# A change to a kernel

A Trainium2 kernel in Tile. Each change is traced through the code before it is run; then its result is given, and at the end why.

## The inputs

From the reference program:

~~~python
D_MODEL = 1024
BATCH = 1
SEQ = 256
DEPTH = 1
D_MIX = D_MODEL
D_CONV = D_MIX // 2
CONV_GROUPS = 8
D_GLA = D_MIX - D_CONV
GLA_HEADS = 4
HEAD_V = D_GLA // GLA_HEADS
HEAD_K = HEAD_V // 2
D_GLA_K = GLA_HEADS * HEAD_K
GATE_RANK = 16
GATE_NORMALIZER = 16.0
CHUNK = 64
D_FF = 2816
CONV_WIDTH = 3
EPS = 1e-6
SPLIT_SIZES = (D_CONV, D_CONV, D_CONV,
               D_GLA_K, D_GLA_K, D_GLA, D_GLA,
               GATE_RANK, GATE_RANK)
D_IN = sum(SPLIT_SIZES)
DEPTH_2 = 2
HEAD_DIM = 64
N_HEADS_TOTAL = D_MODEL // HEAD_DIM
N_HEADS_FOX = N_HEADS_TOTAL // 2
N_HEADS_SB = N_HEADS_TOTAL - N_HEADS_FOX
N_HEADS_SWA = N_HEADS_TOTAL
N_KV_SWA = max(1, N_HEADS_SWA // 8)
WINDOW = 128
Q_BLOCK = 128
ROPE_THETA = 500000.0
ROPE_DIM = HEAD_DIM // 4
D_FF_2 = ((8 * D_MODEL // 3 + 127) // 128) * 128
N_EXPERTS = 8
TOP_K = 2
D_FF_EXPERT = 7 * D_MODEL // 2
D_PLE = 256
LN_EPS = 1e-5
N_EVEN = (DEPTH_2 + 1) // 2
N_ODD = DEPTH_2 // 2
DEEPNORM_ALPHA = (2.0 * DEPTH_2) ** 0.25
def setup_inputs(seed=0):
    out = dict(first_inputs(seed))
    for name, value in second_inputs(seed + 1).items():
        if name != "x":
            out[name + "_2"] = value
    return out
def setup_inputs(seed=0):
    import zlib
    import numpy as np
    out = dict(_drawn_inputs(seed))
    spreads = {}
    factors = {'gate_bias_fwd': 3.655, 'gate_bias_bwd': 3.135, 'c_sinks_2': 7.821, 'router_b_2': 6.476}
    for name, (base, spread) in spreads.items():
        noise = np.random.default_rng([zlib.crc32(name.encode()), seed]).standard_normal(out[name].shape)
        drawn = base * np.exp(spread * noise) if base else spread * noise
        out[name] = jnp.asarray(drawn.astype(out[name].dtype))
    for name, factor in factors.items():
        out[name] = (out[name] * factor).astype(out[name].dtype)
    return out
~~~

## The kernel

This version passes the check below. Parts that the changes do not touch are left out, as marked.

~~~python
from contextlib import ExitStack
import numpy as np
import concourse.bass as bass
import concourse.tile as tile
from concourse import mybir
from concourse._compat import with_exitstack
F32 = mybir.dt.float32
F32R = mybir.dt.float32r
I32 = mybir.dt.int32
AF = mybir.ActivationFunctionType
ALU = mybir.AluOpType
AX = mybir.AxisListType
PSUM = bass.MemoryType.PSUM
P = 128
T = 256
D = 1024
NB = D // P
# ... lines 18 to 26 left out
class Cols:
    def __init__(self):
        self.n = 0
        self.at = {}
    def add(self, name, n):
        self.at[name] = (self.n, self.n + n)
# ... lines 33 to 42 left out
for _p, _l in (
# ... lines 44 to 47 left out
    ("moe", (("iota", 128), ("before", 64))),
# ... lines 49 to 56 left out
def _const_arrays():
# ... lines 58 to 63 left out
    same = (j // 64) == (i // 64)
# ... lines 65 to 68 left out
    put("before", (np.arange(8)[None, :] < np.arange(8)[:, None]).reshape(1, 64))
# ... lines 70 to 126 left out
def _pack_inputs(x):
# ... lines 128 to 159 left out
    return {
# ... lines 161 to 168 left out
                                     [(1024, 1536)], [(0, 512)], [(2560, 3072)]]),
        "w_out": _pack(a["w_out"][0], _units(0, 1024)),
        "w_up": _pack(a["w_up"][0], ff),
        "w_down": _pack(a["w_down"][0], _units(0, 1024)),
        "ab_in": _pack(a["ab_w_in_2"][0], [[(1024, 1536)], [(0, 512)], [(512, 1024)],
                                           [(1544, 2056)], [(2056, 2568)], [(2568, 3080)]]),
        "ab_out": _pack(a["ab_w_out_2"][0], _units(0, 1024)),
        "ffn_gu": _pack(a["ffn_w_gate_up_2"][0], ff),
        "ffn_dn": _pack(a["ffn_w_down_2"][0], _units(0, 1024)),
        "c_qkv": _pack(a["c_w_qkv_2"][0], [[(1024, 1280)], [(0, 512)], [(512, 1024)]]),
        "c_out": _pack(a["c_w_out_2"][0], _units(0, 1024)),
        "ple_g": pe, "ple_p": pp,
        "moe_gu": moe_gu, "moe_dn": moe_dn,
    }
DUMP = None
@with_exitstack
# ... lines 185 to 191 stand in the diff
    st = ctx.enter_context(tc.tile_pool(name="st", bufs=2))
    gbctx = tc.tile_pool(name="gb", bufs=1, side="right")
    gbp = gbctx.__enter__()
    tctx = tc.tile_pool(name="tmp", bufs=3, side="right")
    tmp = tctx.__enter__()
    mmp = ctx.enter_context(tc.tile_pool(name="mmp", bufs=4, space=PSUM))
    atp = ctx.enter_context(tc.tile_pool(name="atp", bufs=4, space=PSUM))
    def dump(name, ap):
        if DUMP is not None and name in DUMP:
            nc.gpsimd.dma_start(DUMP[name], ap)
    def bank(name="at"):
        return atp.tile([P, 512], F32, name=name, tag="at")
    X = fix.tile([P, 2, D], F32, name="X")
    gb = gbp.tile([P, 2, D], F32, name="gb")
    ictx = tc.tile_pool(name="inp", bufs=1)
    inp = ictx.__enter__()
    yctx = tc.tile_pool(name="yp", bufs=1, side="right")
    yp = yctx.__enter__()
    xt = yp.tile([P, NB, T], F32, name="xt", tag="y2_h")
    cut = SMALL.at["w_fa"][0]
    small1 = tmp.tile([P, cut], F32, name="small1", bufs=1)
    small2 = fix.tile([P, SMALL.n - cut], F32, name="small2")
    cparts = {}
    def load_const(part, pool, eng=nc.scalar):
        a, b = CONST_PARTS[part]
        t = pool.tile([P, b - a], F32, name="cst_" + part)
        eng.dma_start(t, A["const"][:, a:b])
# ... lines 219 to 231 left out
    def SM(name, k=None):
        a, b = SMALL.at[name]
        src, o = (small1, 0) if b <= cut else (small2, cut)
        return src[:, a - o:b - o] if k is None else src[:, a - o + k:a - o + k + 1]
    def load_masks(pool, names, eng=nc.scalar):
        a, b = MASK.at[names[0]][0], MASK.at[names[-1]][1]
        t = pool.tile([P, b - a], I32, name="msk")
        eng.dma_start(t, A["mask"][:, a:b])
        return {n: t[:, MASK.at[n][0] - a:MASK.at[n][1] - a] for n in names}
    queue = [("w_in", g) for g in range(12)] + [("w_out", g) for g in (0, 2, 1, 3)]
    queue += [("w_up", g) for g in range(22)] + [("w_down", g) for g in range(12)]
    queue += [("ab_in", g) for g in range(12)] + [("ab_out", g) for g in (0, 2, 1, 3)]
    queue += [("ffn_gu", g) for g in range(22)] + [("ffn_dn", g) for g in range(12)]
    queue += [("ple_p", 0)] + [("ple_g", g) for g in range(4)]
    queue += [("c_qkv", g) for g in range(5)] + [("c_out", g) for g in (0, 2, 1, 3)]
    moe_queue = []
    for half in range(2):
        blocks = [(e, j) for e in range(4 * half, 4 * half + 4) for j in range(7)]
        for up, down in zip(blocks + [None], [None] + blocks):
            if up is not None:
                moe_queue += [("moe_gu", up[0] * 28 + 4 * up[1] + g) for g in range(4)]
            if down is not None:
                moe_queue += [("moe_dn", down[0] * 14 + 2 * down[1] + g) for g in range(2)]
    queue += moe_queue[:6] + [("rep", 6)] + moe_queue[6:]
# ... lines 256 to 264 stand in the diff
                    self.halves += [(i, 0)] if kg in short else [(i, 0), (i, 1)]
            self.first = {}
            for n, (i, h) in enumerate(self.halves):
                self.first.setdefault(i, n)
            self.parts, self.done, self.whole = [], 0, 0
            self.hold = len(queue)
            self.pools = [(pool, depth)]
            self.turn = None
            self.cap = len(queue)
            self.stop = len(self.halves)
            self.fine = set()
            self.aside = set()
        def pool_of(self, i):
            if self.turn is None or i < self.turn:
                return 0
            i = (i - self.turn) % (MORE + 1 + RAW + LATE)
            return 1 if i < MORE else 3 if i == MORE else 0 if i < MORE + 1 + RAW else 2
        def load(self):
            while len(self.raws) < self.cap:
                i = len(self.raws)
                n = self.pool_of(i)
                pool, bufs = self.pools[n]
# ... lines 287 to 289 left out
                used.append(i)
                key, g = self.q[i]
                raw = pool.tile([P, GW], F32R if key == "room_r" else F32, name="raw")
                w = GW // 2 if (key, g) in short else GW
                if key == "rep":
                    load_gb(g, 2, raw.rearrange("p (n d) -> p n d", n=2))
                elif key not in ("room", "room_r"):
                    self.eng.dma_start(raw[:, :w], A[key][g][:, :w])
                self.raws.append(raw)
        def other(self, item):
# ... lines 300 to 306 stand in the diff
                hi = hlp.tile([P, GW // 2], F32R, name="wh")
                lo = hlp.tile([P, GW // 2], F32R, name="wl")
                step = GW // 8 if i in self.fine else GW // 2
                for c in range(0, GW // 2, step):
                    raw = self.raws[i][:, h * GW // 2 + c:h * GW // 2 + c + step]
                    S.activation(hi[:, c:c + step], raw, AF.Copy)
                    if n in self.aside:
                        nc.gpsimd.tensor_tensor(lo[:, c:c + step], raw, hi[:, c:c + step], op=ALU.subtract)
                    else:
                        keep(V.tensor_tensor(lo[:, c:c + step], raw, hi[:, c:c + step], op=ALU.subtract))
                self.parts.append((hi, lo))
                if n + 1 == len(self.halves) or self.halves[n + 1][0] != i:
                    self.whole = i + 1
                self.load()
        def take(self, key):
            while self.q[self.at][0] in ("rep", "room", "room_r"):
                self.at += 1
            assert self.q[self.at][0] == key, (self.q[self.at], key)
            self.at += 1
            return Granule(self, self.first[self.at - 1])
    class Granule:
# ... lines 328 to 334 stand in the diff
            self.s.done += 1
    ordered = [False]
    def keep(ins):
        return tc.keep_in_program_order(ins) if ordered[0] else ins
    main = Stream(queue, rawp, RAW)
    for n, key in enumerate(queue[1:], 1):
        if queue[n - 1][0] != key[0] and queue[n - 1][0] in ASIDE and queue[n - 1][0] != "moe":
            main.aside |= {main.first[n] + i for i in ASIDE[queue[n - 1][0]]}
    main.fine |= {0, 1}
    main.aside |= {main.first[queue.index(("ple_p", 1))] + i for i in ASIDE["moe"]}
    stream = [main]
    def granule(key):
        return stream[0].take(key)
# ... lines 348 to 351 left out
    class Parts:
        def __init__(self, h, l):
            self.h, self.l = h, l
    class Split:
        def __init__(self, pool, n, name, tag=None):
            if isinstance(tag, tuple):
                self.h, self.l = (pool.tile([P, n, T], F32R, name=name, tag=t) for t in tag)
                return
            if tag is not None:
                both = pool.tile([P, n, 2, T], F32R, name=name, tag=tag)
                self.h, self.l = both[:, :, 0], both[:, :, 1]
                return
            self.h = pool.tile([P, n, T], F32R, name=name + "_h")
            self.l = pool.tile([P, n, T], F32R, name=name + "_l")
        def put(self, k, src, n=1, parts=slice(0, P)):
            dst_h, dst_l = self.h[parts, k:k + n], self.l[parts, k:k + n]
# ... lines 368 to 370 left out
    def flush():
        while put_off:
# ... lines 373 to 385 left out
    def _part(g, banks, a, k0, nk, kb, n, evac):
        nm = n // P
        per = GW // 2 // n
        for half in range(0, nk, per):
            hi, lo = g.get(half // per)
            for m in range(nm):
                for k in range(half, min(nk, half + per)):
                    c = (k - half) * n + m * P
# ... lines 394 to 397 left out
                if m == nm - 1:
                    g.free(half // per)
                if m % 2 == 1 or m == nm - 1:
                    flush_once()
                    if k0 + half + per >= kb:
                        evac(m // 2, banks[m // 2])
                    yield
    def _tok(gs, a, kb, evac):
        for tt in range(2):
            ts_ = slice(tt * P, tt * P + P)
            for g, banks, k0, nk, u in gs:
                for half in range(0, nk, 2):
                    hi, lo = g.get(half // 2)
                    for k in range(half, half + 2):
                        w = slice((k - half) * 512, (k - half) * 512 + 512)
                        mm3(banks[tt], a.h[:, k0 + k, ts_], a.l[:, k0 + k, ts_], hi[:, w], lo[:, w],
                            start=(k0 + k == 0), stop=(k0 + k == kb - 1))
                    if tt == 1:
                        g.free(half // 2)
                    flush_once()
                    if k0 + half + 2 == kb:
                        evac(u, tt, banks[tt])
                    yield
    def proj_tok(key, kb, a, evac, u=0, pair=None):
# ... lines 422 to 424 left out
        while i < n:
# ... lines 426 to 435 left out
        yield from _tok([(granule(key), banks[u], 4, 4, u) for u in range(2)], a, NB, evac)
    def run(*gens):
        for g in gens:
            for _ in g:
                pass
    class Fill:
        def __init__(self, *gens):
            self.gens = list(gens)
        def step(self, n=1):
            while n and self.gens:
                try:
                    next(self.gens[0])
# ... lines 448 to 450 left out
        def drain(self):
            run(*self.gens)
# ... lines 453 to 466 left out
    def rsqrt(v, n, which, name, scale=1.0, while_=None):
# ... lines 468 to 470 left out
        if while_ is not None:
# ... lines 472 to 480 left out
    class Sums:
        def __init__(self, total):
            self.ps = bank()
            self.n, self.total = 0, total
# ... lines 485 to 498 left out
    def turn_in(tt, then, halves=(0, 1)):
        for h in halves:
            def turn(h=h):
                ps = atp.tile([P, 4, P], F32, name="xT", tag="at")
                for i in range(4):
                    TE.transpose(ps[:, i], X[:, tt, (4 * h + i) * P:(4 * h + i + 1) * P], ident)
# ... lines 505 to 514 left out
    class PreNorm:
        def __init__(self, gname, pool):
            self.g = gname
            self.a = Split(pool, NB, "a")
            self.ss = st.tile([P, 2], F32, name="pn_ss")
            self.s2 = st.tile([P, 2, 2], F32, name="pn_s2")
# ... lines 521 to 529 left out
        def square(self, tt):
            for u in range(2):
                junk = tmp.tile([P, 512], F32, name="sq", tag="sq2", bufs=2)
                S.activation(junk, X[:, tt, u * 512:u * 512 + 512], AF.Square, accum_out=self.s2[:, tt, u:u + 1])
            if tt == 1:
                V.tensor_tensor(self.ss, self.s2[:, :, 0], self.s2[:, :, 1], op=ALU.add)
        def factor(self, pool, v, scale, between=None):
            r = rsqrt(v, 2, 0, "rms", scale)
            if between is not None:
# ... lines 539 to 543 left out
    def post_rms(row, pool, tag, then):
# ... lines 545 to 547 left out
        def evac(u, tt, ps):
# ... lines 549 to 552 left out
            if u == 1:
# ... lines 554 to 556 left out
                for q in range(2):
                    cs = slice(q * 512, q * 512 + 512)
                    V.scalar_tensor_tensor(X[:, tt, cs], y[:, tt, cs], r, X[:, tt, cs], op0=ALU.mult, op1=ALU.add)
# ... lines 560 to 571 left out
    main.cap = 2
    main.load()
    nc.sync.dma_start(X, A["x"].rearrange("t p d -> p t d"))
    main.cap = len(queue)
    main.load()
# ... lines 577 to 584 left out
    with tc.tile_pool(name="gla", bufs=1, side="right") as gp, tc.tile_pool(name="gla2", bufs=2, side="right") as gp2:
# ... lines 586 to 610 left out
        def evac_gb(j, ps):
            t = gp2.tile([P, 2, T], F32, name="hf2", tag="scm")
            V.tensor_tensor(t, cva[:, 2 * j:2 * j + 2], ps, op=ALU.mult)
            yb.put(2 * j, t, 2)
# ... lines 615 to 624 left out
        yb = Split(yp, NB, "y2")
# ... lines 626 to 715 left out
        def head_out(h, sm_):
# ... lines 717 to 721 left out
            for d in range(2):
                for c in range(4):
                    s = state[d][c]
                    if s is None:
# ... lines 726 to 733 left out
        for h in range(4):
            sm_ = scores(h)
            F.step(1)
            if prev is not None:
# ... lines 738 to 746 left out
    with tc.tile_pool(name="mo", bufs=1, side="right") as mo:
        pn = PreNorm("g_ffn_pre", inp)
        F = Fill(proj_cross("w_out", yb, post_rms(0, mo, "y", pn.tokens)))
        F.step(4)
        for hp in range(2):
            R = spread([rr[:, 4 * hp + i:4 * hp + i + 1] for i in range(4)])
            F.step(2)
            for r in range(2):
                h = 2 * hp + r
                t = mo.tile([P, T], F32, name="hf", bufs=2)
                V.scalar_tensor_tensor(t, oc[:, h], SM("gla_norm", 0), R[:, r * T:r * T + T],
                                       op0=ALU.mult, op1=ALU.mult)
                V.tensor_tensor(t, t, sgo[hp][:, r], op=ALU.mult)
                yb.put(4 + h, t)
        F.drain()
        dump("y1", yb.h)
    yctx.__exit__(None, None, None)
    dump("x1", X)
    a = pn.a
    hctx = tc.tile_pool(name="hid", bufs=1, side="right")
    hid = hctx.__enter__()
    h_ = Split(hid, NFF, "hid")
    with tc.tile_pool(name="cgv", bufs=2, side="right") as cgp:
        def conv_evac(j):
            got = {}
            def evac(b, ps):
                dst = cgp.tile([P, 2, T], F32, name=("cg", "cv")[b])
                for i in range(2):
                    conv(dst[:, i], ps[:, i], "conv_ffn", b * NFF + 2 * j + i, 2 * NFF)
                if b == 0:
                    act(dst, dst, AF.Silu)
                    got["g"] = dst
                else:
                    cg = got["g"]
# ... lines 781 to 783 left out
        first = [mmp.tile([P, 512], F32, name="mm") for _ in range(2)]
# ... lines 785 to 804 left out
        run(proj_tok("w_up", NB, a, evac_first, pair=0))
        R = r_R[0][1]
        for j in range(1, 11):
            def evac(b, ps, ev=conv_evac(j)):
                u = cgp.tile([P, 2, T], F32, name="cu")
                V.tensor_tensor(u, ps, over(R), op=ALU.mult)
                ev(b, u)
            run(proj("w_up", NB, a, evac))
    a = Split(inp, NB, "a")
    with tc.tile_pool(name="mo", bufs=1, side="right") as mo:
        evac = post_rms(1, mo, "y", lambda tt: split_in(a, tt))
        for u in range(2):
            run(proj_tok("w_down", NFF, h_, evac, u, pair=4 if u else None))
    hctx.__exit__(None, None, None)
    tctx.__exit__(None, None, None)
    dump("x2", X)
    class LayerNorm:
        def __init__(self, row, then, func, gb=gb):
            if row is not None:
                load_gb(row, 2)
            self.then, self.func, self.gb = then, func, gb
            self.st = st.tile([P, 2, 2, 6], F32, name="ln_st")
        def evac(self, u, tt, ps):
            xs = X[:, tt, u * 512:u * 512 + 512]
            V.scalar_tensor_tensor(xs, xs, ALPHA, ps, op0=ALU.mult, op1=ALU.add)
            self.sums(u, tt)
        def sums(self, u, tt):
            V.bn_stats(self.st[:, tt, u], X[:, tt, u * 512:u * 512 + 512])
            if u == 1:
# ... lines 834 to 844 left out
        def centre(self, tt, mv):
            for u in range(2):
                cs = slice(u * 512, u * 512 + 512)
                keep(V.scalar_tensor_tensor(X[:, tt, cs], X[:, tt, cs], mv[:, 0:1], self.gb[:, 0, cs],
                                            op0=ALU.subtract, op1=ALU.mult))
        def scale(self, tt, r):
            for u in range(2):
                cs = slice(u * 512, u * 512 + 512)
                keep(V.scalar_tensor_tensor(X[:, tt, cs], X[:, tt, cs], r, self.gb[:, 1, cs],
                                            op0=ALU.mult, op1=ALU.add))
    class Ple:
        def __init__(self, pool, p, pp):
            self.pool, self.p, self.pp = pool, p, pp
# ... lines 858 to 874 left out
        def gate(self, a, then, pieces=1):
            def evac(u, tt, ps):
                t = self.pool.tile([P, 512], F32, name="sg", tag="sg", bufs=2)
                step = 512 // pieces if (u, tt) == (1, 1) else 512
                for c in range(0, 512, step):
# ... lines 880 to 882 left out
                    V.tensor_tensor(X[:, tt, cs], X[:, tt, cs], t[:, w], op=ALU.add)
# ... lines 884 to 886 left out
    def pipelined(n, first, second, third, fill):
        held = {}
        for i in range(n + 3):
            if i < n:
                held[i] = first(i)
# ... lines 892 to 899 left out
    o_ = Split(yp, NB, "y2")
    with tc.tile_pool(name="att", bufs=1, side="right") as ap_, tc.tile_pool(name="att2", bufs=3, side="right") as aw:
# ... lines 902 to 920 left out
        run(proj_tok("ab_in", NB, a, to_tok(vt), pair=0))
        run(proj("ab_in", NB, a, to(qT, 0.125)))
# ... lines 923 to 966 left out
        def softmax_rows(ss, extra=None, mx=None):
            sm = aw.tile([P, 2], F32, name="sm")
            if mx is None:
                mx = aw.tile([P, 2], F32, name="mx")
                for i in range(2):
                    V.tensor_reduce(mx[:, i:i + 1], ss[:, spans[i]], axis=AX.X, op=ALU.max)
            nm = aw.tile([P, 2], F32, name="nm")
            if extra is None:
# ... lines 975 to 980 left out
            if extra is not None:
# ... lines 982 to 995 left out
        held = {}
        def values(v, base):
            def third(h, w):
# ... lines 999 to 1005 left out
                if r == 1:
                    for i in range(2):
                        rows = slice(i * 64, i * 64 + 64)
                        o_.put(base + blk, po[rows, i:i + 1], 1, rows)
# ... lines 1010 to 1042 left out
        def sb_weights(h, got):
            pz, sp = got
# ... lines 1045 to 1048 left out
            act(az[:, :384], pz[:, :384], AF.Exp)
            db = diag_blocks(az)
            V.tensor_tensor(db, db, msb, op=ALU.bitwise_and)
            return az
        a = Split(inp, NB, "a")
        ln = LayerNorm(2, lambda tt: split_in(a, tt), AF.Silu)
        F = Fill(proj_cross("ab_out", o_, ln.evac))
        left = [8]
        def fill():
            if left[0] > 0:
                left[0] -= 1
                F.step(1)
        pipelined(8, sb_scores, sb_weights, values(vst, 4), fill)
        F.drain()
        dump("o1", o_.h)
    yctx.__exit__(None, None, None)
    dump("x3", X)
    hctx = tc.tile_pool(name="hid", bufs=1, side="right")
    hid = hctx.__enter__()
    h_ = Split(hid, NFF, "hid")
    with tc.tile_pool(name="cgv", bufs=2, side="right") as cgp:
        u0 = hid.tile([P, 2, T], F32, name="u0")
        def evac_first(u, tt, ps):
            act(u0[:, tt], ps[:, 0:T], AF.Silu)
            V.tensor_tensor(u0[:, tt], u0[:, tt], ps[:, T:], op=ALU.mult)
            if tt == 1:
                def back():
                    pb = atp.tile([P, 2, T], F32, name="ub", tag="at")
                    for i in range(2):
                        for t in range(2):
                            TE.transpose(pb[:, i, t * P:t * P + P], u0[:, t, i * P:i * P + P], ident)
                    h_.put(0, pb, 2)
                put_off.append(back)
        run(proj_tok("ffn_gu", NB, a, evac_first, pair=0))
        for j in range(1, 11):
# ... lines 1084 to 1090 left out
            run(proj("ffn_gu", NB, a, evac))
    with tc.tile_pool(name="ple", bufs=1) as pl:
        pt = pl.tile([P, 2, T], F32, name="pt")
        nc.scalar.dma_start(pt, A["pt"][0])
        pts = Split(pl, 2, "pts")
        pts.put(0, pt, 2)
        ple = Ple(pl, pts, pl.tile([P, 2, D], F32, name="pp"))
        a = Split(inp, NB, "a")
        ln = LayerNorm(4, lambda tt: split_in(a, tt), AF.Sigmoid)
        for u in range(2):
            run(proj_tok("ffn_dn", NFF, h_, ln.evac, u, pair=4 if u else None))
        hctx.__exit__(None, None, None)
        gbctx.__exit__(None, None, None)
        hctx = tc.tile_pool(name="hid2", bufs=1, side="right")
        hid2 = hctx.__enter__()
        run(ple.side())
        dump("x4", X)
        a2 = Split(hid2, NB, "a2")
        run(ple.gate(a, lambda u, tt, cs: split_in(a2, tt, (u,))))
        flush()
    a = a2
    dump("x5", X)
    ictx.__exit__(None, None, None)
    rawx = ctx.enter_context(tc.tile_pool(name="rawx", bufs=MORE))
    rawz = ctx.enter_context(tc.tile_pool(name="rawz", bufs=1))
    main.pools += [(rawx, MORE), (None, 0), (rawz, 1)]
# ... lines 1117 to 1123 stand in the diff
    lg, place, sel8, comb, rank = (R8[n] for n in ("lg", "place", "sel8", "comb", "rank"))
    cnt = fix.tile([P, 1], F32, name="cnt")
    cnti = fix.tile([P, 1], I32, name="cnti")
    BF = mybir.dt.bfloat16
    selb = fix.tile([P, 2, 8], BF, name="selb")
    strib = fix.tile([P, P], BF, name="strib")
    onesb = fix.tile([P, P], BF, name="onesb")
    with tc.tile_pool(name="swa", bufs=1, side="right") as ap_, tc.tile_pool(name="swa2", bufs=3, side="right") as aw:
        load_const("swa", ap_)
        table(AF.Exp)
        V.tensor_copy(strib, C("stri"))
# ... lines 1135 to 1147 left out
        def evac_kv(j, ps):
            S.activation(kT[:, 0], ps[:, 0], AF.Copy)
            S.activation(vT, ps[:, 1], AF.Copy)
            def more():
# ... lines 1152 to 1161 left out
            put_off.append(more)
# ... lines 1163 to 1168 left out
        run(proj("c_qkv", NB, a, evac_kv, n=256))
        run(proj("c_qkv", NB, a, evac_q(0)))
# ... lines 1171 to 1184 left out
        def swa_values(h, w):
# ... lines 1186 to 1191 left out
            if r == 1:
                src = po[kv * 64:kv * 64 + 64]
                for i in range(2):
                    o_.put(blk, src[:, i:i + 1], 1, slice(i * 64, i * 64 + 64))
        o_ = Split(hid2, NB, "a2")
# ... lines 1197 to 1201 left out
        def router():
# ... lines 1203 to 1206 left out
            def sums():
# ... lines 1208 to 1210 left out
                V.tensor_reduce(rg, ps[:, 0:64].rearrange("p (k e) -> p e k", e=8), axis=AX.X, op=ALU.add)
                V.tensor_reduce(rb, ps[:, 64:128].rearrange("p (k e) -> p e k", e=8), axis=AX.X, op=ALU.add)
# ... lines 1213 to 1216 left out
        class RoutedNorm(LayerNorm):
            def sums(self, u, tt):
                V.bn_stats(self.st[:, tt, u], X[:, tt, u * 512:u * 512 + 512])
# ... lines 1220 to 1235 left out
            def norm(self, tt, mv, r):
                m = st.tile([P, 1], F32, name="ln_m")
                V.scalar_tensor_tensor(m, mv[:, 0:1], -1.0, r, op0=ALU.mult, op1=ALU.mult)
                for u in range(2):
                    cs = slice(u * 512, u * 512 + 512)
                    S.activation(X[:, tt, cs], X[:, tt, cs], AF.Identity, scale=r, bias=m)
# ... lines 1242 to 1247 left out
            def route(self, tt, mv, r, lp):
# ... lines 1249 to 1256 left out
                V.tensor_tensor(ge, ge, C("before").rearrange("p (a b) -> p a b", a=8), op=ALU.mult)
                V.tensor_tensor(gt, gt, ge, op=ALU.max)
                V.tensor_reduce(place[:, tt], gt, axis=AX.X, op=ALU.add)
                V.tensor_scalar(selb[:, tt], place[:, tt], 1.5, None, op0=ALU.is_lt)
                V.tensor_scalar(sel8[:, tt], place[:, tt], 1.5, None, op0=ALU.is_lt)
                if tt == 0:
                    put_off.append(lambda: ranks(0))
        first_oh = []
        def slots(oh, rk, e, tt):
            V.tensor_scalar(oh[:, tt], C("iota"), rk[:, tt, e:e + 1], sel8[:, tt, e:e + 1],
                            op0=ALU.is_equal, op1=ALU.mult)
        def new_slots():
            return st.tile([P, 2, P], F32, name="oh", bufs=1)
        def ranks(tt):
            pk = mmp.tile([P, 512], F32, name="mm")
            if tt == 0:
                TE.matmul(pk[:, 0:8], strib, selb[:, 0], start=True, stop=True)
            else:
                TE.matmul(pk[:, 0:8], onesb, selb[:, 0], start=True, stop=False)
                TE.matmul(pk[:, 0:8], strib, selb[:, 1], start=False, stop=False)
                TE.matmul(pk[:, 8:16], onesb, selb[:, 0], start=False, stop=False)
                TE.matmul(pk[:, 8:16], onesb, selb[:, 1], start=False, stop=True)
            V.tensor_copy(rank[:, tt], pk[:, 0:8])
            if tt == 0:
                first_oh.append(new_slots())
            slots(first_oh[0], rank, 0, tt)
            if tt == 1:
                V.tensor_reduce(cnt, pk[:, 8:16], axis=AX.X, op=ALU.max)
                V.tensor_copy(cnti, cnt)
        ln = RoutedNorm(None, None, AF.Exp)
        ln.lp, ln.mr = {}, {}
        F = Fill(proj("c_qkv", NB, a, evac_q(1)))
        count = [0]
        F2 = Fill(proj_cross("c_out", o_, ln.evac))
        def fill():
            count[0] += 1
            if count[0] <= 10:
                F.step(1)
                if count[0] == 10:
                    flush()
            elif count[0] > 26 and count[0] <= 34:
                F2.step(1)
        pipelined(16, swa_scores, turned, swa_values, fill)
        F2.drain()
        dump("o2", o_.h)
        flush()
    hctx.__exit__(None, None, None)
    main.pools[2] = (ctx.enter_context(tc.tile_pool(name="rawy", bufs=LATE)), LATE)
    with tc.tile_pool(name="moe", bufs=1, side="right") as mp, tc.tile_pool(name="moe2", bufs=2, side="right") as mw, \
            tc.tile_pool(name="moeh", bufs=2, side="right") as mh:
        Y = mp.tile([P, 2, D], F32, name="Y")
        def gates():
            oh1, oh2, t8 = (mp.tile([P, 2, 8], F32, name=n) for n in ("oh1", "oh2", "t8"))
            m1, m2, ga = (mp.tile([P, 2, 1], F32, name=n) for n in ("m1", "m2", "ga"))
            for oh, m, n in ((oh1, m1, 0.0), (oh2, m2, 1.0)):
                V.tensor_scalar(oh, place, n, None, op0=ALU.is_equal)
                V.tensor_tensor(t8, oh, lg, op=ALU.mult)
                V.tensor_reduce(m, t8, axis=AX.X, op=ALU.add)
            V.tensor_tensor(m2, m2, m1, op=ALU.subtract)
            tc.keep_in_program_order(act(m2, m2, AF.Exp))
            table(AF.Silu)
            V.tensor_scalar(ga, m2, 1.0, None, op0=ALU.add)
            V.reciprocal(ga, ga)
            V.tensor_tensor(m2, m2, ga, op=ALU.mult)
            V.tensor_tensor(oh1, oh1, ga.to_broadcast([P, 2, 8]), op=ALU.mult)
            V.tensor_tensor(oh2, oh2, m2.to_broadcast([P, 2, 8]), op=ALU.mult)
            V.tensor_tensor(comb, oh1, oh2, op=ALU.add)
            gain = main.other(("rep", 6)).rearrange("p (n d) -> p n d", n=2)
            for tt in range(2):
                nc.gpsimd.tensor_tensor(X[:, tt], X[:, tt], gain[:, 0], op=ALU.mult)
                nc.gpsimd.tensor_tensor(X[:, tt], X[:, tt], gain[:, 1], op=ALU.add)
            main.hold = len(queue)
        touched = []
        def gather(rk, e, wait=None, into=None):
            xg = mp.tile([P, NB, 2, P], F32R, name="xg", tag="xg") if into is None else into[0]
            def products(ps, b, tt):
                for i in range(4):
                    k = 4 * b + i
                    TE.matmul(ps[:, i], X[:, tt, k * P:k * P + P], oh[:, tt],
                              start=(tt == 0 and i == 0), stop=(tt == 1 and i == 3))
            def room():
                return atp.tile([P, 4, P], F32, name="xgp", tag="at")
            if wait is not None:
                oh = first_oh[0]
                banks = [room() for _ in range(2)]
                for b in range(2):
                    products(banks[b], b, 0)
                wait()
            else:
                oh = new_slots() if into is None else into[1]
                for tt in range(2):
                    slots(oh, rk, e, tt)
            for b in range(2):
                ks = slice(4 * b, 4 * b + 4)
                if wait is None:
                    ps = room()
                    products(ps, b, 0)
                    products(ps, b, 1)
                else:
                    products(banks[b], b, 1)
                    ps = mw.tile([P, 4, P], F32, name="v", tag="sg")
                    for i in range(4):
                        g, c = SM("ln_r_g", 4 * b + i), SM("ln_r_b", 4 * b + i)
                        if i % 2:
                            V.tensor_scalar(ps[:, i], banks[b][:, i], g, c, op0=ALU.mult, op1=ALU.add)
                        else:
                            S.activation(ps[:, i], banks[b][:, i], AF.Identity, scale=g, bias=c)
                S.activation(xg[:, ks, 0], ps, AF.Copy)
                V.tensor_tensor(xg[:, ks, 1], ps, xg[:, ks, 0], op=ALU.subtract)
                yield xg, oh
        class Expert:
            def __init__(self, e, xg, oh):
                self.e, self.xg, self.oh = e, xg, oh
                self.hts, self.py = [], []
                self.gT = mw.tile([P, T], F32R, name="gT")
                self.gs = mw.tile([P, 1], F32, name="gslot")
            def gates(self):
                e, gt_ = self.e, self.oh
# ... lines 1375 to 1386 left out
            def up(self, j, before=iter(()), soon=False):
                pg = mmp.tile([P, 512], F32, name="mm")
                pu = mmp.tile([P, 512], F32, name="mm")
                for kh in range(2):
                    if kh == 1:
                        run(before)
                    for ps in (pg, pu):
                        g = granule("moe_gu")
                        for half in range(2):
                            hi, lo = g.get(half)
                            for k in range(2):
                                kk, w = 4 * kh + 2 * half + k, slice(k * 512, k * 512 + 512)
                                mm3(ps, self.xg[:, kk, 0], self.xg[:, kk, 1], hi[:, w], lo[:, w],
                                    start=(kk == 0), stop=(kk == 7))
                            g.free(half)
                        flush_once()
                        next(before, None)
# ... lines 1404 to 1408 left out
                def turn():
# ... lines 1410 to 1412 left out
                    if soon:
                        split(pt)
                    else:
                        put_off.append(lambda: split(pt))
                def split(pt):
                    hh = mh.tile([P, 4, P], F32R, name="hh")
                    hl = mh.tile([P, 4, P], F32R, name="hl")
                    pv = pt.rearrange("p (a b) -> p a b", a=4)
                    S.activation(hh, pv, AF.Copy)
                    V.tensor_tensor(hl, pv, hh, op=ALU.subtract)
                    self.hts.append((hh, hl))
# ... lines 1424 to 1427 left out
            def down(self, j, after=iter(())):
                if not self.py:
                    self.py = [bank(), bank()]
                for q in range(2):
                    g = granule("moe_dn")
                    for half in range(2):
                        hi, lo = g.get(half)
                        kk = 2 * q + half
                        hh, hl = self.hts[j]
                        for n in range(2):
                            w = slice(n * 512, n * 512 + 512)
                            mm3(self.py[n], hh[:, kk], hl[:, kk], hi[:, w], lo[:, w],
                                start=(j == 0 and kk == 0), stop=(j == 6 and kk == 3))
                        g.free(half)
                    flush_once()
                    next(after, None)
            def finish(self, last=None):
# ... lines 1445 to 1451 left out
                def scatter(u, tt):
# ... lines 1453 to 1456 left out
                    if not touched:
                        V.scalar_tensor_tensor(Y[:, tt, cs], X[:, tt, cs], ALPHA, ps, op0=ALU.mult, op1=ALU.add)
                    else:
                        V.tensor_tensor((Y if last is None else X)[:, tt, cs], Y[:, tt, cs], ps, op=ALU.add)
                def all_at_once():
                    for tt in range(2):
                        for u in range(2):
                            scatter(u, tt)
                            last(u, tt)
                def one(n):
                    scatter(n // 2, n % 2)
                    if n < 3:
                        put_off.append(lambda: one(n + 1))
                    else:
                        touched.append(self.e)
                put_off.append(all_at_once if last is not None else lambda: one(0))
        def experts(rk, half, wait=None, end=None, start=None, into=None, more=False):
            coming = iter(()) if start is not None else gather(rk, 4 * half, wait, into)
            before = None
            for e in range(4 * half, 4 * half + 4):
                if before is None:
                    got = [next(coming) if start is None else start]
                    if wait is not None:
                        run(coming)
                ex = Expert(e, *got[0])
                ex.up(0, coming)
                if before is not None:
                    before.down(6)
                    before.finish()
                ex.gates()
                if e % 4 == 3 and end is not None:
                    end.load()
                for j in range(1, 7):
                    ex.up(j, soon=(j == 6 and e % 4 == 3))
                    if j == 6 and (e % 4 < 3 or more):
                        coming = gather(rk, e + 1, None, into)
                        got = []
                        ex.down(5, (got.append(next(coming)) for _ in range(1)))
                    else:
                        ex.down(j - 1)
                before = ex
            if end is None:
                before.down(6, coming)
                before.finish()
            else:
                before.down(6, end.split_p())
                before.finish(end.norm().sums)
            return got[0]
        put_off.append(gates)
        first = experts(rank, 0, lambda: ranks(1), more=True)
# ... lines 1507 to 1513 stand in the diff
                flush()
            run(gather(rank, 4, into=first))
        stream[0] = main
        main.cap, main.stop = len(queue), len(main.halves)
        main.load()
        class End:
            def load(self):
                self.pt = mw.tile([P, 2, T], F32, name="pt", bufs=1)
                tc.keep_in_program_order(nc.gpsimd.dma_start(self.pt, A["pt"][1]))
                self.a = None
            def split_p(self):
                pts = Split(mp, 2, "pts", "xg")
                self.ple = Ple(mw, pts, main.other(("room", 0)).rearrange("p (n d) -> p n d", n=2))
                yield
                pts.put(0, self.pt, 2)
                yield
            def norm(self):
                def split(tt):
                    if self.a is None:
                        self.a = Parts(*(main.other(("room_r", n)).rearrange("p (k t) -> p k t", k=NB) for n in range(2)))
                    split_in(self.a, tt)
                return LayerNorm(None, split, AF.Sigmoid, main.other(("rep", 8)).rearrange("p (n d) -> p n d", n=2))
        end = End()
        experts(rank, 1, end=end, start=first)
        def out_part(u, tt, cs):
            nc.sync.dma_start(out[tt, :, cs], X[:, tt, cs])
        run(end.ple.side())
        while end.a is None:
            flush_once()
        run(end.ple.gate(end.a, out_part, 2))
def kernel(**inputs):
    import concourse.bacc as _bacc
    import concourse.tile as _tile
    from concourse.bass_utils import run_bass_kernel_spmd as _run
    packed = _pack_inputs(inputs)
    nc = _bacc.Bacc("TRN2", target_bir_lowering=False, num_devices=1)
    arrays, A = {}, {}
    for name, a in packed.items():
# ... lines 1552 to 1558 left out
    got = r.results[0]["out_0_dram"]
    return np.ascontiguousarray(got).reshape(1, T, D)
~~~

## The check

Each version is built for the chip and then run in the instruction-level simulator with its race detector on. The run must end, and the outputs must be finite and agree with the reference within bounds. A version can fail by a data race, a semaphore race, a deadlock, NaN or inf, wrong values, a read of memory that it has not written, or a refusal by the build. The simulator fills memory that was never written with NaN and refuses most reads of bytes that still belong to an earlier tile. Tile gives a tile its slot at its first write; tiles of one tag take their slots in the order in which the code first writes them, while other ready work may be reordered; a deadlock over slots is found when the kernel is built. The race detector takes semaphore waits and drains, with what follows from them, as order. Queue order serves between TensorE's matmuls and transposes, except in the row-tile case below; on another engine it does not order a compute instruction's write after an earlier compute instruction's read, whatever the distance. It also counts as data races, when nothing orders them, two engines on one PSUM bank and 32-partition quadrant, reads included; two matmuls from different row tiles of one tiling mode into one bank and quadrant; and two Pool instructions in which different Q7 cores both read or both write the same 16 partitions, the cores being counted from each operand's start partition. A wait on an engine's compute instruction covers its earlier compute instructions. Most reads of SBUF or PSUM bytes last written under another tensor's name are refused, padding included.

## Change 1, to the kernel above

~~~diff
--- before.py
+++ after.py
@@ -185,7 +185,7 @@
 def block_kernel(ctx: ExitStack, tc: tile.TileContext, A: dict, out: bass.AP):
     nc = tc.nc
     V, S, TE = nc.vector, nc.scalar, nc.tensor
-    RAW, MORE, LATE, HALVES, AHEAD = 5, 8, 2, 4, 3
+    RAW, MORE, LATE, HALVES, KEPT = 5, 8, 2, 4, 2
     fix = ctx.enter_context(tc.tile_pool(name="fix", bufs=1))
     rawp = ctx.enter_context(tc.tile_pool(name="raw", bufs=RAW))
     hlp = ctx.enter_context(tc.tile_pool(name="hl", bufs=HALVES))
@@ -256,9 +256,9 @@
     queue += [("rep", 8), ("room", 0)] + [("room_r", n) for n in range(2)] + [("ple_p", 1)] + [("ple_g", g) for g in range(4, 8)]
     short = {("w_down", 5), ("w_down", 11), ("ffn_dn", 5), ("ffn_dn", 11)}
     class Stream:
-        def __init__(self, queue, pool, depth, eng=nc.sync):
+        def __init__(self, queue, pool, depth, eng=nc.sync, room=HALVES):
             self.q, self.at, self.raws, self.used = queue, 0, [], {}
-            self.eng = eng
+            self.eng, self.room = eng, room
             self.halves = []
             for i, kg in enumerate(queue):
                 if kg[0] not in ("rep", "room", "room_r"):
@@ -300,7 +300,7 @@
             self.load()
             return self.raws[self.q.index(item)]
         def split(self, upto):
-            while len(self.parts) < min(upto, self.stop) and len(self.parts) - self.done < HALVES:
+            while len(self.parts) < min(upto, self.stop) and len(self.parts) - self.done < self.room:
                 n = len(self.parts)
                 i, h = self.halves[n]
                 self.load()
@@ -328,7 +328,7 @@
         def __init__(self, stream, n):
             self.s, self.n = stream, n
         def get(self, h):
-            self.s.split(self.n + h + 1 + AHEAD)
+            self.s.split(self.n + h + self.s.room)
             return self.s.parts[self.n + h]
         def free(self, h):
             assert self.s.done == self.n + h
@@ -1117,7 +1117,7 @@
     main.turn = len(main.raws)
     main.hold = queue.index(("rep", 6))
     half = queue.index(("moe_gu", 4 * 28))
-    main.stop = main.first[half]
+    main.stop = main.first[half] + KEPT
     main.cap = next(i for i in range(half, len(queue)) if main.pool_of(i) == 3)
     load_const("moe", fix)
     R8 = {n: fix.tile([P, 2, 8], F32, name=n) for n in ("lg", "place", "sel8", "comb", "rank", "rank2")}
@@ -1507,7 +1507,7 @@
         flush()
         most = nc.values_load(cnti[0:1, 0:1], min_val=0, max_val=T)
         with tc.If(most > P):
-            stream[0] = Stream(moe_queue, *main.pools[3], eng=nc.gpsimd)
+            stream[0] = Stream(moe_queue, *main.pools[3], eng=nc.gpsimd, room=HALVES - KEPT)
             V.tensor_scalar(R8["rank2"], rank, -float(P), None, op0=ALU.add)
             for half in range(2):
                 experts(R8["rank2"], half, into=first)
~~~

### Trace

1. Hunks in order.
- Constants: `AHEAD` (3) goes and `KEPT = 2` arrives; `HALVES` stays 4.
- `Stream.__init__`: new argument `room=HALVES`, stored in `self.room`.
- `split`: the bound `< HALVES` becomes `< self.room`. It governs the tags `wh` and `wl` of pool `hl`, four slots each.
- `get`: the target `n + h + 1 + AHEAD` becomes `n + h + self.s.room`.
- `main.stop`: two halves later, so main splits two halves of the second MoE half before the `If`.
- The side stream in the `If` gets `room=HALVES - KEPT`, which is 2.

2. Names. `HALVES` is a local of `block_kernel`, assigned before the class statement, so the default value resolves to 4. `KEPT` is read in the same function. The only printed reader of `AHEAD` was `get`, now rewritten. Any use in the omitted lines cannot be seen. The default `main = Stream(queue, rawp, RAW)` has room 4, so its `get` asks for `n + h + 4`, the same number as `n + h + 1 + 3`. Main before the MoE is therefore unaltered.

3. Is the weight granule of the kept halves loaded before the `If`? `split` calls `self.load()` and then indexes `self.raws[i]`; if item `half` lay at or past `main.cap`, that index would fail.
- Queue indices: w_in 0–11, w_out 12–15, w_up 16–37, w_down 38–49, ab_in 50–61, ab_out 62–65, ffn_gu 66–87, ffn_dn 88–99, ple_p 100, ple_g 101–104, c_qkv 105–109, c_out 110–113.
- The first six MoE items are 114–119, rep is 120, and the rest start at 121.
- One MoE half has 28 blocks of 6 items, 168 items, so `half` is 114 + 168 + 1 = 283.

4. `main.turn = len(main.raws)`. At the last `get` of item 104, done equals that half L and parts reach L + 4, so item 105 is split whole and item 106 by half. `whole` is 106. With five raw slots, items up to 110 are then loaded, giving turn 111. The line that decides when a slot counts as free (287 to 289) is left out; 111 follows if it frees a slot once its item is whole. The period is 8 + 1 + 5 + 2 = 16. (283 − 111) mod 16 = 12, pool 0. The cap is the first index from 283 with remainder 8, which is 295. Items 283 to 294 lie below the cap, so item 283 is loadable. The danger case, 283 itself in pool 3, would need a turn of 99 or 115.

5. Does the extra split change which raw slots are occupied at the `If`? After both halves of 283, `whole` is 284 and `self.load()` runs again. Items 283 and 284 sit in pool 0, 285 and 286 in pool 2, 287 to 294 in pool 1; the next pool-0 item is 296, past the cap. The freed slot is not refilled before the `If`. Pool 3 (`rawz`) last held item 279, split whole before 283, so the side stream finds that buffer free of main's unread data.

6. When are the kept halves written? Let D be `main.first[283]`; stop is D + 2. Items 281 and 282 are the last `moe_dn` pair, halves D − 4 to D − 1.
- `get` of D − 4: target D, clipped by nothing; parts D.
- `get` of D − 3: target D + 1, done D − 3, parts D + 1; the new tile takes the slot of D − 4, whose matmuls are already issued.
- `get` of D − 2: target D + 2, parts D + 2.
- `get` of D − 1: target D + 3, clipped to D + 2; nothing is split.
After the last `free`, done is D and two tiles of each tag stay live. They have been written by the `S.activation` and the `V.tensor_tensor` of `split`, all issued before the `If`. Since first writes of a tag follow the code, these cannot slip behind the side stream's tiles.

7. Question: can the side stream run in two slots while main holds two?
- First trip: `get(0)` at n = 0 asks for 2, done 0; halves 0 and 1 are written into the slots left by D − 2 and D − 1. `whole` becomes 1, and the next raw may load into `rawz`.
- `free(0)` makes done 1. `get(1)` asks for 3; parts − done = 1, so half 2 is written in the slot of half 0, whose `mm3` calls are already issued.
- Middle trip k: done k, parts k + 1 become k + 2; the new tile needs only half k − 1 to be finished.
- Last trip: `min(upto, self.stop)` clips at the number of halves; nothing more is asked.
`up` and `down` both go `get(half)`, `mm3`, `g.free(half)` in strict sequence, so no consumer holds two halves. `parts[n + h]` always exists, because done equals n + h at each `get`.

8. That count relies on a slot being taken from whatever is free. A strict rotation over four slots would send the third side tile to a kept slot, whose readers come only after the `If`: a cycle. Tile's scheduler allocates from a free pool, and printed code needs that too: `self.py = [bank(), bank()]` keeps two `at` slots over all of `down(0)` to `down(6)`, while `gather` takes further `at` tiles through `room()` at `down(5)` and in the next expert's `up(0)`. Slots held out of turn are thus ordinary; no cycle follows.

9. Could the side stream be stopped by the single `rawz` buffer? Raw i + 1 waits for both halves of raw i to be split. Both `split` writes for half 2i + 1 wait for the matmuls of half 2i − 1, issued earlier on TensorE. The chain runs strictly backwards in program order.

10. After the `If`: `main.stop = len(main.halves)` and `take` returns item 283 with n = D. `get(0)` asks for D + 4, done D, parts D + 2, so the two halves of 284 are written into the two slots the side stream used, and the kept pair is returned. `assert self.s.done == self.n + h` holds with D. If the branch is not taken, the kept data is untouched; if taken, its slots were never handed out. These tiles cross the `If` just as `X`, `Y` and the loaded raws 283 to 294 do, with Tile making the waits.

11. Legality. Each split instruction keeps engine, shape and dtype: ScalarE copy to SBUF F32R, VectorE subtract in SBUF. For half D no element of `aside` applies, since the loop excludes "moe", and the later entry starts at `ple_p` 1, beyond the MoE. PSUM use is not altered; no pool grows, so no space sum is due. VectorE and ScalarE read `raws[283]`, whose bytes the sync DMA wrote under that same tile name.

12. Weighing. No definite fault stands. The riskiest new access is the TensorE read of the kept `wh`/`wl` pair after a taken `If`; it is closed by `len(self.parts) - self.done < self.room` with room 2, leaving 2 + 2 = 4 slots. Residual risks are the omitted raw-slot rule and an unseen use of `AHEAD`. The expected result is that the check is passed.

Verdict before the run: it passes the check (chance of passing: 87 in 100).

### Result

The version deadlocked.

~~~text
DeadlockException: Deadlock detected!
Tile oh_21886 (needed by I-21887, InstTensorScalarPtr from kernel.py::1266) is waiting for a slot of tag 'oh' (without tag= or offset=, a tile's tag is its name) of pool 'st' (bufs=1); all of that tag's slots are held by oh_12111.
Tile wh_12251 (needed by I-12230, BassTileConditionalBlock from kernel.py::1509) is waiting for a slot of tag 'wh' (without tag= or offset=, a tile's tag is its name) of pool 'hl' (bufs=4); only 2 of that tag's slots are held (by wh_12155, wh_12176), but this control-flow block can't start until as many are free as its body uses.
Tile raw_20934 (needed by I-20935, InstDMACopy from kernel.py::297) is waiting for a slot of tag 'raw' (without tag= or offset=, a tile's tag is its name) of pool 'raw' (bufs=5); all of that tag's slots are held by raw_11793, raw_20914, raw_20916, raw_20918, raw_20920.
Tile raw_20956 (needed by I-20957, InstDMACopy from kernel.py::297) is waiting for a slot of tag 'raw' (without tag= or offset=, a tile's tag is its name) of pool 'rawy' (bufs=2); all of that tag's slots are held by raw_11817, raw_11846.
Tile raw_21000 (needed by I-21001, InstDMACopy from kernel.py::297) is waiting for a slot of tag 'raw' (without tag= or offset=, a tile's tag is its name) of pool 'rawx' (bufs=8); all of that tag's slots are held by raw_11872, raw_11894, raw_11916, raw_11939, raw_11963, raw_11992, raw_12018, raw_12040.
If the tiles on a line above must be live at the same time, raise bufs= for their tag or give some of them another tag.
  line 1556, in kernel: with _tile.TileContext(nc) as tc:
~~~

## Trying a fix

The decisive line concerns the conditional block at 1509: `wh_12251`, tag `wh`, pool `hl`, bufs 4. Two slots are held, by `wh_12155` and `wh_12176`, and the block needs as many free slots as its body uses. `main.stop = main.first[half] + KEPT` leaves exactly those two tiles live; `TE` reads them only after the `If`. The side stream's `room` of 2 limits how far `split` runs ahead in code, but its many tiles draw on the same four-slot tag, so the block likely reserves more than two. It waits for the kept pair, which waits for it. The `oh`, `raw`, `rawy` and `rawx` lines concern later work behind the block. A repair can give the body a tag that no kept tile occupies, within four slots. Choosing the tag in `split`, the only printed allocator of these tiles, does that and keeps the early split.

~~~diff
--- before.py
+++ after.py
@@ -305,6 +305,7 @@
                 i, h = self.halves[n]
                 self.load()
-                hi = hlp.tile([P, GW // 2], F32R, name="wh")
-                lo = hlp.tile([P, GW // 2], F32R, name="wl")
+                bank_ = "b" if self.room < HALVES or n // KEPT % 2 else "a"
+                hi = hlp.tile([P, GW // 2], F32R, name="wh", tag="wh" + bank_, bufs=KEPT)
+                lo = hlp.tile([P, GW // 2], F32R, name="wl", tag="wl" + bank_, bufs=KEPT)
                 step = GW // 8 if i in self.fine else GW // 2
                 for c in range(0, GW // 2, step):
~~~

Before item 283 lie 282 weight items, four of them short, so the kept halves are 560 and 561. Both get tag `a`; the body uses only `b`, whose two slots held 558 and 559, read before the `If`. Main alternates pairs, so half n still follows n - 4 into its slot, and the total remains four slots per kind. The risk is a further reservation or ordering fault that the first deadlock hid; nothing printed points to one. Chance of passing: 85 in 100.

The patched version passed the check.

The run confirms that the kept pair and the block no longer compete for one tag; the patched version was not run on a chip. The patch cures the fault for the check and gives up nothing of the change: both halves are still split early, in four slots per kind. It rests on the kept pair, 560 and 561, falling in tag `a`; another queue length could break that. No other printed place needs mending.

## Why change 1 failed

The rule that decides the case is in the message: a control-flow block "can't start until as many are free as its body uses", and that count is not printed. `room=HALVES - KEPT` bounds only `len(self.parts) - self.done` while the code is traced; here it did not bring the count down to the two slots left. Before the change, `main.stop = main.first[half]` left no split half live at the `If`, so all four slots could be free for the body.

On a chip. The build stops while the instructions are being ordered, so no program exists and nothing reaches a chip.

The trace in hindsight. Step 8 went wrong. It asked whether slots rotate or come "from whatever is free", and closed with "no cycle follows". It never asked when the block itself may start. Its evidence, `self.py = [bank(), bank()]`, concerns slots held between ordinary instructions, not across a `tc.If`. Step 7's count of live halves is right, and the patched version runs the body in two slots per kind; but it and step 12 took the Python bound for a reservation, hence "2 + 2 = 4".

Step 10 wrongly compared the kept pair with `X`, `Y` and raws 283 to 294. Raw 283 does not even cross the `If`: this change splits both its halves before it, so its last read comes earlier. The body takes no new slot from the tags of those in their pools: the side stream loads from `main.pools[3]`, that is `rawz`. It does take new slots of `wh` and `wl`.

What would have shown it: the `If` is scheduled as one unit, and its experts split through the same `hlp`. The patched version makes the side stream's limit of two a limit of the tag itself, which is what those steps had assumed. The queue arithmetic of steps 3 to 5 recounts correctly on its assumed turn of 111.

To carry over. When a change keeps tiles that the body does not use live across a Tile `If`, check each tag from which the body takes new slots: the free slots must cover what the block counts for its body before it starts. A Python-side cap on how far tracing runs ahead need not lower that count: here a cap of two left it above two.
